# A change to a kernel

A Trainium2 kernel in Tile. Each change is traced through the code before it is run; then its result is given, and at the end why.

## The inputs

From the reference program:

~~~python
D_MODEL = 1024
BATCH = 1
SEQ = 1024
DEPTH = 2
GRID_W = 64
CTX_LEN = 256
N_MIXERS = 3
Q_BLOCK = 128
ROPE_THETA = 10000.0
LN_EPS = 1e-5
RMS_EPS = 1e-6
D_FF = 4 * D_MODEL
MLA_HEADS = 8
MLA_Q_RANK = 512
MLA_KV_RANK = 256
MLA_NOPE = 128
MLA_ROPE = 64
MLA_V = 128
NA_HEADS = 16
NA_HEAD_DIM = D_MODEL // NA_HEADS
NA_WIN_ROWS = 8
NA_WIN_COLS = 16
GQA_HEAD_DIM = 128
GQA_Q_HEADS = D_MODEL // GQA_HEAD_DIM
GQA_KV_HEADS = GQA_Q_HEADS // 4
GQA_GROUP = GQA_Q_HEADS // GQA_KV_HEADS
kernel_name = "hybrid_mla_na_gqa_dit_trunk"
_drawn_inputs = setup_inputs
def setup_inputs(seed: int = 0) -> dict:
    key = jax.random.key(seed)
    ks = iter(jax.random.split(key, 32))
    beta = (8.0 * DEPTH) ** -0.25
    n_a = len(range(0, DEPTH, N_MIXERS))
    n_b = len(range(1, DEPTH, N_MIXERS))
    n_c = len(range(2, DEPTH, N_MIXERS))
    D = D_MODEL
    def nrm(shape, s=1.0):
        return jax.random.normal(next(ks), shape, jnp.float32) * s
    def w(shape, fan_in, g=1.0):
        return nrm(shape, g * fan_in ** -0.5)
    def gain(shape):
        return 1.0 + nrm(shape, 0.05)
    return {
        "x": nrm((BATCH, SEQ, D)),
        "c": nrm((BATCH, D)),
        "ctx": nrm((BATCH, CTX_LEN, D)),
        "c_ctx": nrm((D,)),
        "ada_w": w((DEPTH, D, 6 * D), D),
        "ada_b": nrm((DEPTH, 6 * D), 0.02),
        "ln1_g": gain((DEPTH, D)),
        "ln1_b": nrm((DEPTH, D), 0.02),
        "ln2_g": gain((DEPTH, D)),
        "ln2_b": nrm((DEPTH, D), 0.02),
        "mlp_w1": w((DEPTH, D, D_FF), D),
        "mlp_w2": w((DEPTH, D_FF, D), D_FF, beta),
        "mla_w_dq": w((n_a, D, MLA_Q_RANK), D),
        "mla_q_norm": gain((n_a, MLA_Q_RANK)),
        "mla_w_uq": w((n_a, MLA_Q_RANK, MLA_HEADS * (MLA_NOPE + MLA_ROPE)), MLA_Q_RANK),
        "mla_w_dkv": w((n_a, D, MLA_KV_RANK + MLA_ROPE), D),
        "mla_kv_norm": gain((n_a, MLA_KV_RANK)),
        "mla_w_ukv": w((n_a, MLA_KV_RANK, MLA_HEADS * (MLA_NOPE + MLA_V)), MLA_KV_RANK),
        "mla_w_o": w((n_a, MLA_HEADS * MLA_V, D), MLA_HEADS * MLA_V, beta),
        "na_w_qkv": w((n_b, D, 3 * NA_HEADS * NA_HEAD_DIM), D),
        "na_b_qkv": nrm((n_b, 3 * NA_HEADS * NA_HEAD_DIM), 0.02),
        "na_rpb": nrm((n_b, NA_HEADS, 2 * NA_WIN_ROWS - 1, 2 * NA_WIN_COLS - 1), 0.1),
        "na_w_o": w((n_b, NA_HEADS * NA_HEAD_DIM, D), NA_HEADS * NA_HEAD_DIM, beta),
        "gqa_w_qkv": w((n_c, D, (GQA_Q_HEADS + 2 * GQA_KV_HEADS) * GQA_HEAD_DIM), D),
        "gqa_q_norm": gain((n_c, GQA_HEAD_DIM)),
        "gqa_k_norm": gain((n_c, GQA_HEAD_DIM)),
        "gqa_w_o": w((n_c, GQA_Q_HEADS * GQA_HEAD_DIM, D), GQA_Q_HEADS * GQA_HEAD_DIM, beta),
    }
def setup_inputs(seed=0):
    import zlib
    import numpy as np
    out = dict(_drawn_inputs(seed))
    spreads = {}
    factors = {'mla_w_dq': 2.907,
     'mla_q_norm': 8.0,
     'mla_w_uq': 2.906,
     'mla_kv_norm': 8.0,
     'na_b_qkv': 8.0,
     'na_rpb': 22.166}
    for name, (base, spread) in spreads.items():
        noise = np.random.default_rng([zlib.crc32(name.encode()), seed]).standard_normal(out[name].shape)
        drawn = base * np.exp(spread * noise) if base else spread * noise
        out[name] = __import__('jax').numpy.asarray(drawn.astype(out[name].dtype))
    for name, factor in factors.items():
        out[name] = (out[name] * factor).astype(out[name].dtype)
    return out
~~~

## The kernel

This version passes the check below. Parts that the changes do not touch are left out, as marked.

~~~python
import math
from contextlib import ExitStack
import numpy as np
import concourse.bass as bass
import concourse.tile as tile
from concourse import mybir
from concourse.masks import make_identity
F32 = mybir.dt.float32
F32R = mybir.dt.float32r
AF = mybir.ActivationFunctionType
ALU = mybir.AluOpType
AX = mybir.AxisListType.X
PSUM = bass.MemoryType.PSUM
DRAM = bass.MemoryType.DRAM
P = 128
D = 1024
KD = 8
NCTX = 256
NLAT = 1024
NTOK = NCTX + NLAT
GR = [(0, 256), (256, 512), (768, 512)]
ALPHA = math.sqrt(2.0)
LN_EPS = 1e-5
RMS_EPS = 1e-6
H0 = 8
SCALE0 = 192.0 ** -0.5
NFF = 32
NEG = -1e30
def grp_of(t):
    for g, (o, n) in enumerate(GR):
        if o <= t * P < o + n:
            return g, t * P - o
    raise ValueError(t)
class Trunk:
    def __init__(self, tc, ins, out):
        self.tc = tc
        self.nc = tc.nc
        self.a = ins
        self.out = out
    def f(self, ap):
        return ap.bitcast(F32)
    def split_ps(self, hi, lo, ps):
        nc = self.nc
        nc.scalar.copy(hi, ps)
        nc.vector.tensor_tensor(lo, ps, self.f(hi), op=ALU.subtract)
    def split_sb(self, hi, lo, src, hi_eng="act", lo_eng="pool"):
        nc = self.nc
        h = nc.scalar.copy(hi, src) if hi_eng == "act" else nc.vector.tensor_copy(hi, src)
        e = nc.gpsimd if lo_eng == "pool" else nc.vector
        return h, e.tensor_tensor(lo, src, self.f(hi), op=ALU.subtract)
    def mm3(self, out, ah, al, bh, bl, first, last, more=False):
        mm = self.nc.tensor.matmul
        mm(out, lhsT=ah, rhs=bh, start=first, stop=False, skip_group_check=more)
        mm(out, lhsT=ah, rhs=bl, start=False, stop=False, skip_group_check=more)
        return mm(out, lhsT=al, rhs=bh, start=False, stop=last, skip_group_check=more)
    def after(self, f, *ins):
        with ExitStack() as es:
            for i in ins:
                es.enter_context(self.tc.issue_after(i.ins))
            return f()
    def setup(self, es):
        nc, tc, a = self.nc, self.tc, self.a
        cp = es.enter_context(tc.tile_pool(name="const", bufs=1))
        self.cp = cp
        edge = es.enter_context(tc.tile_pool(name="edge", bufs=1, side="right"))
        nc.vector.memset(edge.tile([P, 56], F32, name="edge"), 0.0)
        self.dp = es.enter_context(tc.tile_pool(name="dram", bufs=1, space=DRAM))
        self.wp = es.enter_context(tc.tile_pool(name="wring", bufs=1))
        self.psp = es.enter_context(tc.tile_pool(name="psum", bufs=1, space=PSUM))
        cv = cp.tile([P, KD, 2], F32, name="cv")
        nc.scalar.dma_start(cv, a["cvec"])
        self.ident = cp.tile([P, P], F32, name="ident")
        make_identity(nc, self.ident)
        self.expo = cp.tile([P, 1], F32, name="expo")
        nc.vector.memset(self.expo, -0.5)
        self.sT = cp.tile([P, KD, 32], F32, name="sT")
        nc.vector.memset(self.sT, 0.0)
        e = cp.tile([P, KD, 2], F32, name="cve")
        nc.scalar.activation(e, cv, AF.Exp, scale=-1.0)
# ... lines 80 to 82 left out
        self.mc = [[cp.tile([P, 16, 2], F32, name=f"mc{l}{g}") for g in range(3)] for l in range(2)]
        self.hs = [[cp.tile([P, 2, KD], F32, name=f"hs{i}{v}") for v in range(2 if i != 2 else 1)] for i in range(3)]
        self.grow = [[self.dp.tile([2, D], F32, name=f"grow{l}{i}") for i in range(2)] for l in range(2)]
    def consts(self):
        nc, cp, a = self.nc, self.cp, self.a
        self.cols = cp.tile([P, 4, 2, KD], F32, name="cols")
        nc.sync.dma_start(self.cols, a["lncols"])
        self.bcol = cp.tile([P, 24], F32, name="bcol")
        nc.sync.dma_start(self.bcol, a["bqkv"])
        self.bqs = cp.tile([P, 8], F32, name="bqs")
        nc.vector.tensor_scalar(self.bqs, self.bcol[:, 0:8], 0.125, None, op0=ALU.mult)
    def bank(self, tag, name, shape=(P, 512)):
        return self.psp.tile(list(shape), F32, tag=tag, bufs=2 if tag == "t" else 3, name=name)
    def wload(self, src, shape, nm, hi_eng="act", lo_eng="pool"):
        raw = self.wp.tile(shape, F32, tag="raw", bufs=3, name=f"raw{nm}")
        self.nc.sync.dma_start(raw, src)
        h = self.wp.tile(shape, F32R, tag="wh", bufs=2, name=f"wh{nm}")
        lo = self.wp.tile(shape, F32R, tag="wl", bufs=2, name=f"wl{nm}")
        self.split_sb(h, lo, raw, hi_eng, lo_eng)
        return h, lo
    def mods(self, pool, l, g, early=None):
# ... lines 104 to 106 left out
        if first:
            bias = pool.tile([P, 2, 512], F32, tag="adab", bufs=1, name="adab00")
            nc.scalar.dma_start(bias[0:64], a["adab0"])
        def step(k, hv=0):
# ... lines 111 to 120 left out
            else:
                w = pool.tile([P, 2048], F32, tag="adaw", bufs=2, name=f"adaw{l}{g}{k}")
# ... lines 123 to 127 left out
        def fin(hv=0):
# ... lines 129 to 132 left out
            else:
                both = pool.tile([P, 2, 512], F32, tag="adab", bufs=1, name=f"adab{l}{g}")
# ... lines 135 to 168 left out
    def fold_cols(self, i):
        nc = self.nc
        gcol, bcol = self.cols[:, i, 0, :], self.cols[:, i, 1, :]
        l = 0 if i == 0 else 1
        if i == 1:
            sc, sh = self.mc[1][0][:, 8:16, :], self.mc[1][0][:, 0:8, :]
        else:
            sc, sh = self.mc[l][2][:, 0:8, :], self.mc[l][1][:, 8:16, :]
        for v, t in enumerate(self.hs[i]):
            nc.vector.tensor_tensor(t[:, 0, :], gcol, sc[:, :, v], op=ALU.mult)
            nc.vector.tensor_tensor(t[:, 1, :], bcol, sc[:, :, v], op=ALU.mult)
            nc.vector.tensor_tensor(t[:, 1, :], t[:, 1, :], sh[:, :, v], op=ALU.add)
    def rope(self, pool, out, src, t, nh):
# ... lines 182 to 185 left out
        t1 = pool.tile([P, nh, 64], F32, tag="rp1", bufs=2, name="rp1")
        t2 = pool.tile([P, nh, 64], F32, tag="rp2", bufs=2, name="rp2")
# ... lines 188 to 194 left out
    def rstd(self, out, in_, mul, eps):
        nc = self.nc
        nc.vector.tensor_scalar(out, in_, mul, eps, op0=ALU.mult, op1=ALU.add)
        nc.gpsimd.tensor_tensor(out, out, self.expo, op=ALU.pow)
    def p1(self, es):
        nc, tc, a = self.nc, self.tc, self.a
        ckp = es.enter_context(tc.tile_pool(name="ckp", bufs=1, side="right"))
        self.ck = [[ckp.tile([P, 3, n], F32R, name=f"ck{g}{b}") for b in range(2)] for g, (o, n) in enumerate(GR)]
        with ExitStack() as q:
            cqp = q.enter_context(tc.tile_pool(name="cqp", bufs=1, reuse_waits="tile"))
            self.rc = cqp.tile([P, 8, 64], F32, name="rc")
            self.rs = cqp.tile([P, 8, 64], F32, name="rs")
            qn = cqp.tile([P, 512], F32, name="qn")
            kn = cqp.tile([P, 256], F32, name="kn")
            ap = q.enter_context(tc.tile_pool(name="adap", bufs=1))
            def early(i, hv):
                if hv == 0:
                    return cqp.tile([P, 2, 2, 512], F32, tag=f"cq{1 + i // 2}{i % 2}", bufs=1, name=f"adawe{i}")
                return ap.tile([P, 2, 2, 512], F32, tag="adaw", bufs=2, name=f"adawf{i}")
# ... lines 214 to 216 left out
            self.cq = [[cqp.tile([P, 4, n], F32R, tag=f"cq{g}{b}", bufs=1, name=f"cq{g}{b}") for b in range(2)]
                       for g, (o, n) in enumerate(GR)]
            with ExitStack() as s:
                wp = s.enter_context(tc.tile_pool(name="wdq", bufs=1))
                xrs = []
                def load_x(sg):
                    xr = wp.tile([P, KD, 256], F32, tag="xr", bufs=2, name=f"xr{sg}")
                    nc.sync.dma_start(xr, a["xT"][sg])
                    xrs.append(xr)
                load_x(0)
                wq = []
                for k in range(KD):
                    w = self.wp.tile([P, 832], F32, tag="raw", bufs=3, name=f"wr{k}")
                    ld = nc.sync.dma_start(w, a["wdqkv"][k])
                    h = wp.tile([P, 832], F32R, name=f"wdh{k}")
                    lo = wp.tile([P, 832], F32R, name=f"wdl{k}")
# ... lines 233 to 237 left out
                def later():
                    nc.sync.dma_start(self.rc, a["ropec"])
                    nc.sync.dma_start(self.rs, a["ropes"])
                    nc.sync.dma_start(qn, a["qnorm"].partition_broadcast(P))
                    nc.sync.dma_start(kn, a["kvnorm"].partition_broadcast(P))
                    self.consts()
                self.after(later, ld)
                for sg in range(5):
# ... lines 246 to 253 left out
                    for k in range(KD):
                        nc.vector.tensor_scalar(xr[:, k, :], xr[:, k, :], self.mc[0][0][:, 8 + k, v:v + 1],
                                                self.mc[0][0][:, k, v:v + 1], op0=ALU.mult, op1=ALU.add)
                        h = wp.tile([P, 256], F32R, tag="hh", bufs=9, name=f"hh{sg}{k}")
                        lo = wp.tile([P, 256], F32R, tag="hl", bufs=9, name=f"hl{sg}{k}")
# ... lines 259 to 261 left out
                    for tt in range(2):
# ... lines 263 to 272 left out
                        cqn = wp.tile([P, 4, P], F32, tag="cqn", bufs=2, name=f"cqn{t}")
                        sq = cqn.rearrange("p a b -> p (a b)")
                        st = self.cp.tile([P, 4], F32, tag="st", bufs=3, name=f"st{t}")
# ... lines 276 to 282 left out
                        ckn = wp.tile([P, 384], F32, tag="ckn", bufs=2, name=f"ckn{t}")
# ... lines 284 to 288 left out
                        else:
                            kp = wp.tile([P, 1, 64], F32, tag="kp", bufs=1, name=f"kp{t}")
# ... lines 291 to 304 left out
    def p1b(self):
        nc, tc, a = self.nc, self.tc, self.a
        self.qd = [[self.dp.tile([P, 2, n], F32, name=f"qd{h}_{g}") for g, (o, n) in enumerate(GR)]
                   for h in range(H0)]
        self.qs = [[self.dp.tile([P, n], F32, name=f"qs{h}_{g}") for g, (o, n) in enumerate(GR)]
                   for h in range(H0)]
        with tc.tile_pool(name="p1b", bufs=1, reuse_waits="tile") as sp:
            def pe(hg):
                h, lo = self.wload(a["wuqp"][hg], [P, 4, 256], f"p{hg}")
                for g, (o, n) in enumerate(GR):
                    qr = []
                    for i in range(n // P):
# ... lines 317 to 322 left out
                        r = sp.tile([P, 4, 2, 64], F32, tag="qr", bufs=8, name=f"qr{hg}{t}")
                        if g == 0:
                            nc.scalar.copy(r[:, :, 0, :], pp.rearrange("p (a b) -> p a b", b=64))
                        else:
                            x = sp.tile([P, 4, 64], F32, tag="qx", bufs=2, name=f"qx{hg}{t}")
# ... lines 328 to 331 left out
                    for hh in range(4):
# ... lines 333 to 335 left out
                        st = sp.tile([P, 512], F32R, tag="qst", bufs=2, name=f"qst{hg}{g}{hh}")
# ... lines 337 to 341 left out
            def nope(pr):
                h, lo = self.wload(a["wuqn"][pr], [P, 4, 256], f"n{pr}")
                for h2 in range(2):
                    hs = slice(h2 * P, (h2 + 1) * P)
                    for g, (o, n) in enumerate(GR):
                        pp = self.bank("d", f"pn{pr}{h2}{g}")
                        ch, cl = self.cq[g]
                        for k in range(4):
                            self.mm3(pp[:, 0:n], h[:, k, hs], lo[:, k, hs], ch[:, k, :], cl[:, k, :], k == 0, k == 3)
                        st = sp.tile([P, 2, 512], F32R, tag="qn", bufs=3, name=f"qnn{pr}{h2}{g}")
                        self.split_ps(st[:, 0, 0:n], st[:, 1, 0:n], pp[:, 0:n])
                        nc.scalar.dma_start(self.qd[pr * 2 + h2][g], self.f(st[:, :, 0:n]))
# ... lines 354 to 359 left out
    def attn0(self):
        nc, tc, a = self.nc, self.tc, self.a
        self.od = [self.dp.tile([P, H0, 256], F32, name=f"od{i}") for i in range(5)]
        with ExitStack() as es:
            ap, v0, kp, qp, sp, v1 = (es.enter_context(tc.tile_pool(name=n, bufs=1, reuse_waits="tile"))
                                      for n in ("at0a", "at0v", "at0k", "at0q", "at0", "at0w"))
            def proj(pr):
                wh, wl = self.wload(a["wukv"][pr], [P, 2, 512], f"kv{pr}")
                ks, vs = [[None] * 3, [None] * 3], [None] * 10
                def key(h2, g):
                    n = GR[g][1]
                    hs = slice(h2 * P, (h2 + 1) * P)
                    kh = kp.tile([P, n], F32R, tag=f"kh{g}", bufs=2, name=f"kh{pr}{h2}{g}")
                    kl = kp.tile([P, n], F32R, tag=f"kl{g}", bufs=2, name=f"kl{pr}{h2}{g}")
                    pj = self.bank("u", f"pj{pr}{h2}{g}")
                    ch, cl = self.ck[g]
                    for k in range(2):
                        self.mm3(pj[:, 0:n], wh[:, k, hs], wl[:, k, hs], ch[:, k, :], cl[:, k, :], k == 0, k == 1)
                    self.split_ps(kh, kl, pj[:, 0:n])
                    ks[h2][g] = (kh, kl)
                def val(t):
                    g, off = grp_of(t)
                    vp = v1 if pr % 2 else v0
                    vh = vp.tile([P, 256], F32R, tag="vh", bufs=10, name=f"vh{pr}{t}")
                    vl = vp.tile([P, 256], F32R, tag="vl", bufs=10, name=f"vl{pr}{t}")
                    pj = self.bank("u", f"pv{pr}{t}")
                    ch, cl = self.ck[g]
                    sl = slice(off, off + P)
                    for k in range(2):
                        self.mm3(pj[:, 0:256], ch[:, k, sl], cl[:, k, sl], wh[:, k, 256:512], wl[:, k, 256:512],
# ... lines 390 to 395 left out
            def load_q(h, g):
                n = GR[g][1]
                q = qp.tile([P, 2, 512], F32R, tag="q", bufs=4, name=f"q{h}{g}")
                nc.sync.dma_start(self.f(q[:, :, 0:n]), self.qd[h][g])
                s = qp.tile([P, 512], F32R, tag="qs", bufs=4, name=f"qs{h}{g}")
                nc.sync.dma_start(self.f(s[:, 0:n]), self.qs[h][g])
                return q, s
            def softmax(h, t, q, kt, gks):
                g, off = grp_of(t)
                qq, qst = q
                sl = slice(off, off + P)
                st = sp.tile([P, 6], F32, tag="st", bufs=8, name=f"st{h}{t}")
                p = sp.tile([P, NTOK], F32, tag="p", bufs=5, name=f"p{h}{t}")
# ... lines 409 to 423 left out
                n = sum(GR[gk][1] for gk in gks)
                nc.scalar.activation(p[:, 0:n], p[:, 0:n], AF.Exp, bias=st[:, 3:4], accum_out=st[:, 4:5])
                nc.vector.reciprocal(st[:, 5:6], st[:, 4:5])
                (nc.vector.tensor_scalar(p[:, 0:n], p[:, 0:n], st[:, 5:6], None, op0=ALU.mult) if t % 2 else nc.gpsimd.tensor_tensor(p[:, 0:n], p[:, 0:n], st[:, 5:6].broadcast_to([P, n]), op=ALU.mult))
                return p
            def pv(h, h2, pair, ps_, nb, vs):
                po = self.bank("u", f"po{h}{pair}", (P, 256))
                hs = slice(h2 * P, (h2 + 1) * P)
                for b in range(0, nb, 2):
                    pt = self.bank("t", f"pt{h}{pair}{b}", (P, 2, 2, P))
# ... lines 434 to 437 left out
                    th = sp.tile([P, 2, 256], F32R, tag="th", bufs=6, name=f"th{h}{pair}{b}")
                    tl = sp.tile([P, 2, 256], F32R, tag="tl", bufs=6, name=f"tl{h}{pair}{b}")
                    self.split_ps(th, tl, pt.rearrange("p c i q -> p c (i q)"))
                    for c in range(2):
                        vh, vl = vs[b + c]
                        self.mm3(po, vh[:, hs], vl[:, hs], th[:, c, :], tl[:, c, :], b + c == 0, b + c == nb - 1)
                o = sp.tile([P, 256], F32, tag="o", bufs=2, name=f"o{h}{pair}")
                nc.vector.tensor_copy(o, po)
# ... lines 446 to 478 left out
    def bcast(self, pool, src, nm, tag=None):
        t = pool.tile([P, D], F32, tag=tag or nm, bufs=1, name=nm)
        self.nc.sync.dma_start(t, src.partition_broadcast(P))
        return t
    def normalise(self, pool, t, z, xh, halves=None, parts=1):
        nc = self.nc
        st = self.cp.tile([P, 2, 6], F32, tag="bn", bufs=2, name=f"bn{t}")
# ... lines 486 to 489 left out
        mv = self.cp.tile([P, 4], F32, tag="mv", bufs=2, name=f"mv{t}")
# ... lines 491 to 493 left out
        for c in range(0, D, D // parts):
            nc.scalar.activation(xh[:, c:c + D // parts], z[:, c:c + D // parts], AF.Identity, scale=mv[:, 2:3],
                                 bias=mv[:, 3:4])
    def to_hT(self, pool, tag, xhs, pair, hs, nm):
        nc = self.nc
        g, off = grp_of(pair * 2)
        hT = self.hT_tiles(g, pair, nm)
        for k2 in range(KD // 2):
            pt = self.bank("t", f"ht{nm}{pair}{k2}", (P, 2, 256))
# ... lines 503 to 506 left out
            for c in range(2):
                k = k2 * 2 + c
                tmp = pool.tile([P, tag[1]], F32, tag=tag[0], bufs=3, name=f"htmp{nm}{pair}{k}")[:, 0:256]
                nc.scalar.activation(tmp, pt[:, c, :], AF.Identity, scale=hs[:, 0, k:k + 1], bias=hs[:, 1, k:k + 1])
                h, lo = hT[k]
                self.split_sb(h[:, off:off + 256], lo[:, off:off + 256], tmp, hi_eng="dve", lo_eng="pool" if k % 2 else "dve")
    def to_hF(self, xhs, pair, hs, nm):
        nc = self.nc
        g, off = grp_of(pair * 2)
        if g not in self.hf:
            self.hf[g] = self.hfp.tile([P, KD, GR[g][1]], F32, name=f"hf{nm}{g}")
        for k2 in range(KD // 2):
            pt = self.bank("t", f"ht{nm}{pair}{k2}", (P, 2, 256))
            for c in range(2):
                for i in range(2):
                    k = k2 * 2 + c
                    nc.tensor.transpose(pt[:, c, i * P:(i + 1) * P], xhs[i][:, k * P:(k + 1) * P], self.ident)
            for c in range(2):
                k = k2 * 2 + c
                nc.scalar.activation(self.hf[g][:, k, off:off + 256], pt[:, c, :], AF.Identity,
                                     scale=hs[:, 0, k:k + 1], bias=hs[:, 1, k:k + 1])
    def hT_tiles(self, g, pair, nm):
        n = GR[g][1]
        key = (nm, g)
        pool = self.hp0 if g == 0 else self.hp
        if key not in self.hT:
            self.hT[key] = [tuple(pool.tile([P, n], F32R, tag=f"hT{g}_{k}_{b}", bufs=1, name=f"hT{nm}{g}{k}{b}")
                                  for b in range(2)) for k in range(KD)]
        return self.hT[key]
    def wo(self, l, w_dram, resid, hsi, nm, pools=None):
        nc, tc, a = self.nc, self.tc, self.a
        pairs = list(range(5)) if l == 0 else list(range(1, 5))
        self.x1 = {}
        with ExitStack() as es:
            def pool(n):
                return es.enter_context(tc.tile_pool(name=f"{n}{l}", bufs=1, reuse_waits="tile"))
# ... lines 543 to 546 left out
            def load_w(k):
                wr = self.wp.tile([P, D], F32, tag="raw", bufs=3, name=f"wor{l}{k}")
                nc.sync.dma_start(wr, w_dram[k * P:(k + 1) * P, :])
                h = wp.tile([P, D], F32R, name=f"woh{l}{k}")
                lo = wp.tile([P, D], F32R, name=f"wol{l}{k}")
                self.split_sb(h, lo, wr, lo_eng="pool" if k % 2 else "dve")
                w.append((h, lo))
            def load_o(t):
                pair, i = divmod(t, 2)
                o = self.wp.tile([P, KD, P], F32, tag="raw", bufs=3, name=f"or{l}{t}")
                nc.sync.dma_start(o, self.od[pair][:, :, i * P:(i + 1) * P])
                oh = op.tile([P, KD, P], F32R, tag="oh", bufs=2, name=f"oh{l}{t}")
                ol = op.tile([P, KD, P], F32R, tag="ol", bufs=2, name=f"ol{l}{t}")
                self.split_sb(oh, ol, o, lo_eng="dve")
                return oh, ol
            gates, os_, xs_ = {}, {}, {}
            def load_x(t):
                tag, n = ("xr", 4) if l == 0 else (f"x{t // 2 % 2}", 2)
                x = sp.tile([P, D], F32, tag=tag, bufs=n, name=f"xr{l}{t}")
                nc.sync.dma_start(x, resid(t))
                if l == 1:
                    nc.gpsimd.tensor_tensor(x, x, lg, op=ALU.mult)
                    nc.vector.tensor_tensor(x, x, lb, op=ALU.add)
                return x
# ... lines 571 to 580 left out
            def mm(t, o, pys, k):
                for n in range(2):
                    ns = slice(n * 512, (n + 1) * 512)
                    self.mm3(pys[n], o[0][:, k, :], o[1][:, k, :], w[k][0][:, ns], w[k][1][:, ns],
                             k == 0, k == KD - 1)
            def banks(t):
                return [self.bank("ud"[n], f"py{l}{t}{n}") for n in range(2)]
            for pair in pairs:
# ... lines 589 to 592 left out
                for i in range(2):
# ... lines 594 to 601 left out
                    for n in range(2):
                        ns = slice(n * 512, (n + 1) * 512)
                        ty = sp.tile([P, 512], F32, tag="ty", bufs=1, name=f"ty{l}{t}{n}")
                        nc.vector.tensor_tensor(ty, pys[n], gates[v][:, ns], op=ALU.mult)
# ... lines 606 to 608 left out
                    self.x1[t] = self.dp.tile([P, D], F32, name=f"x1d{l}{t}")
                    nc.scalar.dma_start(self.x1[t], x)
                self.to_hF(xhs, pair, self.hs[hsi][v], nm)
                if pair == 2:
                    next(self.upg)
    def mlp(self, l, first, nm2, hpools=None):
        for _ in self.upg:
            pass
        first.close()
        self.down(l, nm2, hpools)
    def up(self, l, first, front, late):
        nc, tc, a = self.nc, self.tc, self.a
        A, B, T, raws = {}, {}, {}, {}
        NP = NFF // 2
# ... lines 623 to 625 left out
        def blocks(g, names):
            for i, n in enumerate(names):
                blk[n] = self.hf[g][:, i % 2 * 4:i % 2 * 4 + 4]
        def opnd(p, n, tags=None):
            tags = tags or [early.get(n + b, n + b) for b in "hl"]
            A[n] = [(self.up_pool if t in "u0u1u2" else p).tile([P, 4, 512], F32R, tag=t, bufs=1, name=f"{n}{b}{l}")
                    for b, t in zip("hl", tags)]
        def split(n):
            for j in range(0, 4, 2):
                self.split_sb(A[n][0][:, j:j + 2], A[n][1][:, j:j + 2], blk[n][:, j:j + 2], lo_eng="dve")
        def comb(o, x, y, op):
            for j in range(0, 4, 2):
                nc.vector.tensor_tensor(blk[o][:, j:j + 2], blk[x][:, j:j + 2], blk[y][:, j:j + 2], op=op)
        def load(fp, i):
            f = 2 * fp + i
            r = self.wp.tile([P, KD, P], F32, tag="raw", bufs=3, name=f"w1r{l}{f}")
            nc.sync.dma_start(r, a["w1"][l, f])
            raws[fp, i] = r
        def pair(ring, fp, n):
            p, tags = (self.wp, ("wh", "wl")) if ring == "w" else (self.ws, ("th", "tl"))
            return [p.tile([P, KD, P], F32R, tag=t, bufs=2, name=f"{t}{l}{fp}{n}") for t in tags]
        def halves(fp, names, h, lo):
            for i, n in enumerate(names):
                B[fp, n] = (h[:, 4 * i:4 * i + 4], lo[:, 4 * i:4 * i + 4])
        def X(fp, ring="w", eng="pool"):
            h, lo = pair(ring, fp, "x")
            self.split_sb(h, lo, raws[fp, 0], lo_eng=eng)
            halves(fp, ("11", "21"), h, lo)
        def Y(fp, ring="w", eng="pool"):
            h, lo = pair(ring, fp, "y")
            s = slice(0, 8) if l == 0 or fp in plain else slice(4, 8)
            self.split_sb(h[:, s], lo[:, s], raws[fp, 1][:, s], lo_eng=eng)
            halves(fp, ("12", "22"), h, lo)
        def Ta(fp, eng="pool"):
            t = T[fp] = tp.tile([P, KD, P], F32, tag="ta", bufs=1, name=f"ta{l}{fp}")
            r0, r1 = raws[fp, 0], raws[fp, 1]
            nc.vector.tensor_tensor(t[:, 0:4], r1[:, 0:4], r0[:, 0:4], op=ALU.subtract)
            nc.vector.tensor_tensor(t[:, 4:8], r1[:, 4:8], t[:, 0:4], op=ALU.subtract)
            h, lo = pair("s", fp, "a")
            self.split_sb(h, lo, t, lo_eng=eng)
            halves(fp, ("T1", "T2"), h, lo)
        def Tb(fp, eng="pool"):
            t = T.pop(fp)
            r0, r1 = raws[fp, 0], raws[fp, 1]
            nc.vector.tensor_tensor(t[:, 0:4], r1[:, 4:8], r1[:, 0:4], op=ALU.subtract)
            nc.vector.tensor_tensor(t[:, 4:8], r0[:, 4:8], t[:, 4:8], op=ALU.subtract)
            h, lo = pair("s", fp, "b")
            self.split_sb(h, lo, t, lo_eng=eng)
            halves(fp, ("T3", "T4"), h, lo)
        def prod(ps, w, x, first, last):
            for k in range(4):
                self.mm3(ps, w[0][:, k, :], w[1][:, k, :], x[0][:, k, :], x[1][:, k, :],
                         first and k == 0, k == 3, not first)
        def put(u, f, g):
            self.put = nc.scalar.copy(u[:, 0], self.f(u[:, 1]))
            nc.vector.tensor_tensor(u[:, 1], self.f(u[:, 1]), self.f(u[:, 0]), op=ALU.subtract)
            nc.scalar.dma_start(self.ud[f][g], self.f(u))
        def out_tile(n, nm_):
            return ep.tile([P, 2, 512], F32R, tag="uhl", bufs=6, name=f"uhl{nm_}")[:, :, 0:n]
        def from_ps(ps, f, g, u, act=False):
            r = self.f(u[:, 1])
            nc.scalar.activation(r, ps, AF.Relu)
            if act:
                nc.scalar.activation(r, r, AF.Square)
            else:
                nc.vector.scalar_tensor_tensor(r, ps, 0.0, r, op0=ALU.max, op1=ALU.mult)
            put(u, f, g)
        def from_sb(ps, x, f, g, nm_):
            u = out_tile(512, nm_)
            r = self.f(u[:, 1])
            nc.vector.tensor_tensor(r, ps, x, op=ALU.add)
            nc.scalar.activation(r, r, AF.Relu)
            nc.scalar.activation(r, r, AF.Square)
            put(u, f, g)
        blocks(1, ("A11", "A12", "S2", "S4"))
        if l == 0:
            hc = [first.tile([P, KD, 256], F32R, name=f"hc{i}") for i in range(2)]
# ... lines 703 to 719 left out
        with ExitStack() as es:
            ap = es.enter_context(tc.tile_pool(name=f"ma{l}", bufs=1, reuse_waits="tile", side="right" if l else "left"))
            for n in (("px", "S3", "A21", "A22", "S2", "S1", "ev") if l else
                      ("S2", "S1h", "ev", "A21", "A22", "S1", "px")):
                if n == "px":
                    px = ap.tile([P, 512], F32, name=f"p1x{l}")
                elif n == "ev":
                    ev = [ap.tile([P, 4, 512], F32R, tag=t, bufs=1, name=f"ev{l}{t}") for t in ("S4h", "S4l")]
# ... lines 728 to 730 left out
            tp = es.enter_context(tc.tile_pool(name=f"mT{l}", bufs=1, reuse_waits="tile", side="right" if l else "left"))
# ... lines 732 to 739 left out
            def ev_tile(n):
                turn[0] += 1
                return ev[turn[0] % 4][:, :, 0:n]
            pts = {}
            def context(fp, n, u):
                f = 2 * fp + n
                if f not in pts:
                    b = self.bank("t", f"st{fp}", (P, 2, 256))
                    pts[2 * fp], pts[2 * fp + 1] = b[:, 0], b[:, 1]
                for k in range(KD):
                    w = B[fp, ("11", "12")[n] if k < 4 else ("21", "22")[n]]
                    self.mm3(pts[f], w[0][:, k % 4, :], w[1][:, k % 4, :], hc[0][:, k, :], hc[1][:, k, :],
                             k == 0, k == KD - 1)
                from_ps(pts[f], f, 0, u)
            turns = [0]
            def half(fp, n, x):
                q = self.bank("ud"[turns[0] % 2], f"pl{l}{fp}{n}{x}")
                turns[0] += 1
                for i in range(2):
                    prod(q, B[fp, ("11", "21", "12", "22")[2 * n + i]], A[f"A{x}{i + 1}"], i == 0, i == 1)
                from_ps(q, 2 * fp + n, x, ev_tile(512), True)
# ... lines 761 to 795 left out
            ep = es.enter_context(tc.tile_pool(name=f"me{l}", bufs=1, reuse_waits="tile"))
            def ctx(fp, n):
                if l == 0:
                    context(fp, n, out_tile(256, f"x{fp}{n}"))
            def x2(fp, eng="pool"):
                X(fp, eng=eng)
            for fp in range(len(plain), NP):
                f0, f1 = 2 * fp, 2 * fp + 1
                todo = []
                if fp + 1 < NP:
                    for i in range(2):
                        load(fp + 1, i)
                    todo = [lambda f=f: f(fp + 1, "dve") if (l, fp, f) == (0, 1, x2) else f(fp + 1)
                            for f in (Ta, x2, Tb, Y)]
                def step():
                    if todo:
                        todo.pop(0)()
                pa, pb, pc = (self.bank("ud"[fp % 2], f"s{x}{l}{fp}") for x in "abc")
                def sb(n):
                    return ep.tile([P, 512], F32, tag=n, bufs=1, name=f"{n}{l}{fp}")
# ... lines 816 to 846 left out
    def down(self, l, nm2, hpools):
# ... lines 848 to 851 left out
        with ExitStack() as es:
            def pool(n, st=es, **kw):
                return st.enter_context(tc.tile_pool(name=f"{n}{l}", bufs=1, reuse_waits="tile", **kw))
# ... lines 855 to 860 left out
            y = {t: yp.tile([P, D], F32, name=f"y{l}{t}") for p in (pairs[::-1] if l else pairs) for t in (2 * p, 2 * p + 1)}
            gates, aff = {}, []
            def gate(v):
                if v not in gates:
                    gates[v] = self.after(lambda: self.bcast(ep, self.grow[l][1][v], f"g2{l}{v}", f"row{v}"), self.loaded)
                return gates[v]
            def weights(bi, fs):
                ws = []
                for i, f in enumerate(fs):
                    wr = self.wp.tile([P, D], F32, tag="raw", bufs=3, name=f"w2r{l}{f}")
                    nc.sync.dma_start(wr, a["mlp_w2"][l, f * P:(f + 1) * P, :])
                    if l == 1 and bi == len(sizes) - 1:
                        nc.gpsimd.tensor_tensor(wr, wr, gate(0), op=ALU.mult)
                    p, tags, n = (xp, ("xh", "xl"), 4) if bi % 2 else ((self.wp, ("wh", "wl"), 2) if i % 2 else
                                                                      (self.ws, ("th", "tl"), 2))
                    h, lo = (p.tile([P, D], F32R, tag=t, bufs=n, name=f"w2{t}{l}{f}") for t in tags)
                    self.split_sb(h, lo, wr)
                    ws.append((h, lo))
                return ws
            def residual(t):
                if not aff:
                    for n in ("ln1_g", "ln1_b"):
                        x = self.bcast(rp, a[n][l], f"{n}{l}", f"row{len(aff)}")
                        nc.vector.tensor_scalar(x, x, ALPHA, None, op0=ALU.mult)
                        aff.append(x)
                x = ep.tile([P, D], F32, tag="xr", bufs=2, name=f"xa{l}{t}")
                nc.sync.dma_start(x, self.x1[t])
                nc.gpsimd.tensor_tensor(x, x, aff[0], op=ALU.mult)
                nc.gpsimd.tensor_tensor(x, x, aff[1], op=ALU.add)
                self.x1[t] = self.dp.tile([P, D], F32, name=f"x1e{l}{t}")
                nc.scalar.dma_start(self.x1[t], x)
            def prep(t, v):
                x = ep.tile([P, D], F32, tag="xr", bufs=2, name=f"xq{l}{t}")
                nc.sync.dma_start(x, self.x1[t])
                nc.gpsimd.tensor_tensor(y[t], y[t], gate(v), op=ALU.mult)
                nc.vector.tensor_tensor(y[t], y[t], x, op=ALU.add)
            fin, ring = [], [0]
            rest = []
            def closing(t, product):
# ... lines 900 to 905 left out
                mv = self.cp.tile([P, 4], F32, tag="mv", bufs=2, name=f"mv{l}m{t}")
                st = self.cp.tile([P, 2, 6], F32, tag="bn", bufs=2, name=f"bn{l}m{t}")
                for n in range(2):
# ... lines 909 to 912 left out
                    else:
                        m = nc.vector.tensor_tensor_reduce(z[:, ns], py, z[:, ns], scale=1.0, scalar=0.0, op0=ALU.add,
                                                           op1=ALU.add, accum_out=st[:, n, 0:1])
                    if n == 0 and rest:
                        self.after(rest.pop(), m)
                hs = [slice(0, 512), slice(512, D)]
                if t == 9:
                    nc.vector.bn_aggr(mv[:, 0:2], st)
                    self.rstd(mv[:, 2:3], mv[:, 1:2], 1.0, LN_EPS)
                    for c in hs:
                        nc.vector.scalar_tensor_tensor(z[:, c], z[:, c], mv[:, 0:1], fin[0][:, c],
                                                       op0=ALU.subtract, op1=ALU.mult)
                    for c in hs:
                        nc.vector.scalar_tensor_tensor(z[:, c], z[:, c], mv[:, 2:3], fin[1][:, c],
                                                       op0=ALU.mult, op1=ALU.add)
# ... lines 928 to 930 left out
                sq = ep.tile([P, D], F32, tag="sq", bufs=1, name=f"sq{t}")
                nc.scalar.activation(sq, z, AF.Square, bias=mv[:, 0:1], accum_out=mv[:, 1:2])
                def second():
                    x, o = hs
                    self.rstd(mv[:, 2:3], mv[:, 1:2], 1.0 / D, LN_EPS)
                    nc.vector.scalar_tensor_tensor(z[:, x], z[:, x], mv[:, 0:1], fin[0][:, x], op0=ALU.add, op1=ALU.mult)
                    nc.vector.tensor_tensor(mv[:, 3:4], mv[:, 0:1], mv[:, 2:3], op=ALU.mult)
                    nc.scalar.activation(z[:, o], z[:, o], AF.Identity, scale=mv[:, 2:3], bias=mv[:, 3:4])
                    nc.vector.scalar_tensor_tensor(z[:, x], z[:, x], mv[:, 2:3], fin[1][:, x], op0=ALU.mult, op1=ALU.add)
                    nc.gpsimd.tensor_tensor(z[:, o], z[:, o], fin[0][:, o], op=ALU.mult)
                    nc.gpsimd.tensor_tensor(z[:, o], z[:, o], fin[1][:, o], op=ALU.add)
                    nc.scalar.dma_start(dst, z)
                rest.append(second)
            def load(bi, fs, p):
                g, off = grp_of(2 * p)
                u = self.up_pool.tile([P, 4, 2, 256], F32R, tag=f"u{ring[0] % 3}", bufs=1, name=f"ub{l}{bi}{p}")
                ring[0] += 1
                for i, f in enumerate(fs):
                    self.loaded = nc.sync.dma_start(self.f(u[:, i]), self.ud[f][g][:, :, off:off + 256])
                return u
            def products(bi, t, i, u, w2, n):
                ns = slice(n * 512, (n + 1) * 512)
                sl = slice(i * P, (i + 1) * P)
                py = self.bank("ud"[n], f"py{l}{bi}{t}{n}")
                for c, (wh, wl) in enumerate(w2):
                    self.mm3(py, u[:, c, 0, sl], u[:, c, 1, sl], wh[:, ns], wl[:, ns], c == 0, c == len(w2) - 1)
                return py, ns
# ... lines 958 to 965 left out
            for bi, fs in enumerate(blocks):
# ... lines 967 to 972 left out
                for p in pairs:
                    v = 1 if p == 0 else 0
                    u = us.pop(p) if p in us else load(bi, fs, p)
                    for i in range(2):
# ... lines 977 to 980 left out
                        if final:
                            pys = [products(bi, t, i, u, w2, n) for n in range(2)]
                            def half(n, t=t, pys=pys):
                                py, ns = pys[n]
                                ty = ep.tile([P, 512], F32, tag="r", bufs=2, name=f"ty{l}{t}{n}")
                                nc.vector.tensor_tensor(ty, py, gates[v][:, ns], op=ALU.mult)
                                nc.gpsimd.tensor_tensor(y[t][:, ns], y[t][:, ns], ty, op=ALU.add)
                            self.normalise(ep, f"{l}m{t}", y[t], y[t], half)
                            if t >= 2:
                                self.x2[t] = self.dp.tile([P, D], F32, name=f"x2d{t}")
                                nc.scalar.dma_start(self.x2[t], y[t])
                            if i == 1:
                                self.to_hT(ep, ("htmp", 256), [y[t - 1], y[t]], p, self.hs[1][v], nm2)
                            continue
                        for n in range(2):
# ... lines 996 to 1007 left out
    def attn1(self, nm, last):
        nc, tc, a = self.nc, self.tc, self.a
        self.od = [None] + [self.dp.tile([P, KD, 256], F32, name=f"oe{i}") for i in range(1, 5)]
        hf = (slice(0, 64), slice(64, 128))
        with ExitStack() as es:
            sp, qp, k1, k0, v0, v1 = (es.enter_context(tc.tile_pool(name=n, bufs=1, reuse_waits="tile"))
                                      for n in ("at1", "at1q", "at1k", "at1j", "at1v", "at1w"))
            kp, vp = (k0, k1), (v0, v1)
            def project(p):
                ws, qS = {}, {}
                kS = kp[p % 2].tile([P, 2, NTOK], F32R, tag="kS", bufs=1, name=f"kS{p}")
                vS = vp[p % 2].tile([P, 10, 2, P], F32R, tag="vS", bufs=1, name=f"vS{p}")
                def mm(s, g):
# ... lines 1021 to 1023 left out
                    pj = self.bank("u", f"nj{p}{s}{g}")
                    hT = self.hT[(nm, g)]
                    wh, wl = ws[s]
                    for k in range(KD):
                        if k in (2, 4, 6):
                            yield
                        self.mm3(pj[:, 0:n], wh[:, k, :], wl[:, k, :], hT[k][0], hT[k][1], k == 0, k == KD - 1)
                    tmp = sp.tile([P, 512], F32, tag="jt", bufs=2, name=f"njt{p}{s}{g}")
                    scale, bias = (0.125, self.bqs[:, p:p + 1]) if s == 0 else (1.0, self.bcol[:, s * 8 + p:s * 8 + p + 1])
                    def put(o, d):
                        nc.scalar.activation(o, pj[d, 0:n], AF.Identity, scale=scale, bias=bias[d, :])
                    put(tmp[:, 0:n], slice(0, P))
                    return tmp[:, 0:n], put
                def query(g):
                    x, put = yield from mm(0, g)
                    q = qp.tile([P, 2, 2, 512], F32R, tag="qS", bufs=3, name=f"qS{p}{g}")
                    for b in range(2):
                        d, e = hf[b], hf[1 - b]
                        put(q[d, b, 0, :], d)
                    for b in range(2):
                        d, e = hf[b], hf[1 - b]
                        nc.gpsimd.tensor_tensor(q[d, b, 1, :], x[d, :], self.f(q[d, b, 0, :]), op=ALU.subtract)
                        nc.scalar.copy(q[e, b, 1, :], self.f(q[d, b, 0, :]))
                        nc.vector.tensor_copy(q[e, b, 0, :], self.f(q[d, b, 1, :]))
                    qS[g] = q
                def key(g):
                    o, n = GR[g]
                    x, put = yield from mm(1, g)
                    for b in range(2):
                        put(kS[hf[b], b, o:o + n], hf[b])
                    for b in range(2):
                        d, e = hf[b], hf[1 - b]
                        nc.gpsimd.tensor_tensor(kS[e, b, o:o + n], x[d, :], self.f(kS[d, b, o:o + n]),
                                                op=ALU.subtract)
                def val(g):
                    o, n = GR[g]
                    x, _ = yield from mm(2, g)
                    pt = self.bank("t", f"nvt{p}{g}", (P, 4, P))
                    m = n // P
                    for i in range(m):
                        nc.tensor.transpose(pt[:, i, :], x[:, i * P:(i + 1) * P], self.ident)
                    src = pt[:, 0:m, :].rearrange("p t (h d) -> p t h d", h=2)
                    t0 = o // P
                    vh = vS[:, t0:t0 + m, :, 0:64]
                    nc.scalar.copy(vh, src)
                    nc.vector.tensor_tensor(vS[:, t0:t0 + m, :, 64:128], src, self.f(vh), op=ALU.subtract)
                early = [(key, 0), (key, 1), (query, 1), (key, 2), (val, 0)]
                late = [(val, 1), (val, 2)]
                def pieces(order):
                    for f, g in order:
                        yield from f(g)
                        yield
                return (qS, kS, vS), pieces(early), (pieces(late), pieces([(query, 2)]))
            def load_bias(p, b):
                gm = sp.tile([P, 896], F32, tag="gm", bufs=2, name=f"gm{p}{b}")
                nc.sync.dma_start(gm, a["rpbx"][p * 2 + b])
                return gm
            def lat(j):
                return list(range(max(j - 1, 0), min(j + 1, 7) + 1))
            def slot(i, j):
                return (i - (0 if j < 4 else 3)) * 2 + j % 4
            def softmax(p, b, j, qS, kS, sc, i, gm):
                q = qS[1 + j // 4]
                ql = slice((j % 4) * P, (j % 4 + 1) * P)
                ks = lat(j)
                nl = len(ks) * P
                o = NCTX + ks[0] * P
                mm = nc.tensor.matmul
                st = sp.tile([P, 6], F32, tag="st", bufs=8, name=f"nst{p}{b}{j}")
                pp = sp.tile([P, 640], F32, tag="pp", bufs=4, name=f"pp{p}{b}{j}")
# ... lines 1094 to 1097 left out
                go = 384 if j == 0 else (640 if j == 7 else 0)
                nc.vector.tensor_tensor_reduce(pp[:, 256:256 + nl], sl[:, 0:nl], gm[:, go:go + nl], scale=1.0,
                                               scalar=-3e38, op0=ALU.add, op1=ALU.max, accum_out=st[:, 0:1])
                nc.vector.tensor_scalar(pp[:, 0:256], sc[:, i, :], 1.0, None, op0=ALU.mult, op1=ALU.max,
                                        accum_out=st[:, 1:2])
                nc.vector.tensor_reduce(st[:, 2:3], st[:, 0:2], axis=AX, op=ALU.max, negate=True)
                n = 256 + nl
                nc.scalar.activation(pp[:, 0:n], pp[:, 0:n], AF.Exp, bias=st[:, 2:3], accum_out=st[:, 3:4])
                nc.vector.reciprocal(st[:, 4:5], st[:, 3:4])
                if p == 7 and j % 2:
                    nc.gpsimd.tensor_tensor(pp[:, 0:n], pp[:, 0:n], st[:, 4:5].broadcast_to([P, n]), op=ALU.mult)
                else:
                    nc.vector.tensor_scalar(pp[:, 0:n], pp[:, 0:n], st[:, 4:5], None, op0=ALU.mult)
                return pp
            def scores(p, half, b, pi, cur, gm):
                qS, kS, vS = cur
                sc = self.bank("d", f"sc{p}{half}{b}{pi}", (P, 2, 256))
                return [softmax(p, b, half * 4 + pi * 2 + i, qS, kS, sc, i, gm) for i in range(2)]
            acc = {}
            def fill():
                def step():
                    while todo and next(todo[0], 0) == 0:
                        todo.pop(0)
                self.after(step, self.mark)
            def transposes(p, half, b, pi, pps):
                nm_ = f"{p}{half}{b}"
                if pi == 0:
                    acc["tc"] = [sp.tile([P, 2, 512], F32R, tag=f"tc{x}", bufs=1, name=f"tc{nm_}{x}")
                                 for x in range(2)]
                    acc["tl"] = [sp.tile([P, 12, P], F32R, tag=f"tl{x}", bufs=1, name=f"tl{nm_}{x}")
# ... lines 1128 to 1133 left out
                fill()
                csl = slice(pi * 256, (pi + 1) * 256)
                self.split_ps(tc_[0][:, :, csl], tc_[1][:, :, csl], pt.rearrange("p c i q -> p c (i q)"))
                for i in range(2):
# ... lines 1138 to 1148 left out
            def values(p, half, b, cur, ot):
# ... lines 1150 to 1167 left out
                to = sp.tile([P, 512], F32, tag="jt", bufs=2, name=f"nto{nm_}")
# ... lines 1169 to 1173 left out
            def drain():
                for _ in todo.pop(0):
                    pass
# ... lines 1177 to 1180 left out
            def finish(p, half, b, pi, pps, cur, late):
                transposes(p, half, b, pi, pps)
                if pi == 1:
                    if half == 0 and b == 0 and todo and todo[0] is late[0]:
                        drain()
                    if b == 0:
                        ots[half] = sp.tile([P, 512], F32, tag="ot", bufs=1, name=f"not{p}{half}")
                    values(p, half, b, cur, ots[half])
# ... lines 1189 to 1212 left out
    def run(self, es):
# ... lines 1214 to 1218 left out
        def pool(st, name, **kw):
            return st.enter_context(tc.tile_pool(name=name, bufs=1, reuse_waits="tile", **kw))
        self.hT = {}
        h, w = ExitStack(), ExitStack()
        def hpools():
            self.hp = pool(h, "hT", side="right")
            self.hp0 = pool(h, "hT0", side="right")
        def front(l):
            self.ud = [[self.dp.tile([P, 2, n], F32, name=f"ud{l}_{f}_{g}") for g, (o, n) in enumerate(GR)]
# ... lines 1228 to 1230 left out
            def late():
                self.ws = pool(st, f"ws{l}")
                self.up_pool = pool(st, f"mu{l}")
# ... lines 1234 to 1244 left out
        def last():
            h.close()
            box.extend(pool(w, n, side="right") for n in ("wow1", "woo1", "wog1"))
# ... lines 1248 to 1253 left out
def layout(i):
# ... lines 1255 to 1294 left out
    def index(kts, j):
        kr = np.tile(qr, len(kts))
        kc = np.concatenate([8 * kt + qc for kt in kts])
        cc = 8 * j + qc
        cs = np.clip(cc - 8, 0, 48)
        ok = (kr[None] >= rs[:, None]) & (kr[None] < rs[:, None] + 8)
        ok &= (kc[None] >= cs[:, None]) & (kc[None] < cs[:, None] + 16)
        dr = kr[None] - qr[:, None] + 7
        dc = np.clip(kc[None] - cc[:, None] + 15, 0, 30)
        return np.where(ok, dr * 31 + dc, 15 * 31)
# ... lines 1305 to 1308 left out
def kernel(**inputs):
# ... lines 1310 to 1314 left out
    aps = {k: nc.dram_tensor("in_" + k, v.shape, F32, kind="ExternalInput").ap() for k, v in arrays.items()}
    out = nc.dram_tensor("out_0", (NLAT, D), F32, kind="ExternalOutput").ap()
# ... lines 1317 to 1324 left out
~~~

## The check

Each version is built for the chip and then run in the instruction-level simulator with its race detector on. The run must end, and the outputs must be finite and agree with the reference within bounds. A version can fail by a data race, a semaphore race, a deadlock, NaN or inf, wrong values, a read of memory that it has not written, or a refusal by the build. The simulator fills memory that was never written with NaN and refuses most reads of bytes that still belong to an earlier tile. Tile gives a tile its slot at its first write; tiles of one tag take their slots in the order in which the code first writes them, while other ready work may be reordered; a deadlock over slots is found when the kernel is built.

## Change 1, to the kernel above

~~~diff
--- before.py
+++ after.py
@@ -931,7 +931,7 @@
                 sq = ep.tile([P, D], F32, tag="sq", bufs=1, name=f"sq{t}")
                 nc.scalar.activation(sq, z, AF.Square, bias=mv[:, 0:1], accum_out=mv[:, 1:2])
                 def second():
-                    x, o = hs
+                    x, o = hs if t < 8 else (slice(0, 768), slice(768, D))
                     self.rstd(mv[:, 2:3], mv[:, 1:2], 1.0 / D, LN_EPS)
                     nc.vector.scalar_tensor_tensor(z[:, x], z[:, x], mv[:, 0:1], fin[0][:, x], op0=ALU.add, op1=ALU.mult)
                     nc.vector.tensor_tensor(mv[:, 3:4], mv[:, 0:1], mv[:, 2:3], op=ALU.mult)
@@ -1031,6 +1031,9 @@
                     tmp = sp.tile([P, 512], F32, tag="jt", bufs=2, name=f"njt{p}{s}{g}")
                     scale, bias = (0.125, self.bqs[:, p:p + 1]) if s == 0 else (1.0, self.bcol[:, s * 8 + p:s * 8 + p + 1])
                     def put(o, d):
+                        if p == 0:
+                            nc.vector.tensor_copy(o, tmp[d, 0:n])
+                            return
                         nc.scalar.activation(o, pj[d, 0:n], AF.Identity, scale=scale, bias=bias[d, :])
                     put(tmp[:, 0:n], slice(0, P))
                     return tmp[:, 0:n], put
~~~

### Trace

1. The diff has two hunks.
   - Hunk 1 is in `closing`, inside `second()`. `x, o = hs` becomes `hs if t < 8 else (slice(0, 768), slice(768, D))`. It touches the column ranges of `z`, `fin[0]` and `fin[1]` (SBUF, [128, 1024] fp32). No tag, tile or bank changes.
   - Hunk 2 is in `project(p)`, inside `mm`. The local `put(o, d)` gains a branch for `p == 0` that issues `nc.vector.tensor_copy(o, tmp[d, 0:n])` and returns before the ScalarE activation that reads `pj`. It touches `tmp` (tag "jt", bufs=2, pool `at1`), and the slices of `qS` and `kS` that `query` and `key` pass as `o`.

2. Hunk 1, values of `t`. For t < 8 the split stays 0:512 and 512:1024. For t = 9 the printed branch `if t == 9:` runs its own form over `hs`. Its end lies in omitted lines 928 to 930, so whether it returns there is not shown. For t = 8 the split is 0:768 and 768:1024. Is any column missed or doubled? 768 + 256 = 1024, disjoint and complete.

3. Hunk 1, arithmetic at t = 8. Columns in `x` get `(z + mv0) * fin[0]`, then `* mv2 + fin[1]` on VectorE. Columns in `o` get `z * mv2 + mv3` with mv3 = mv0 * mv2, then `* fin[0] + fin[1]`. Both equal `(z + mv0) * mv2 * fin[0] + fin[1]`, so moving the border changes only rounding. `hs` itself is not rebound: `x, o` are locals of `second`, and `t` is the argument of `closing`. Does `dma_start(dst, z)` still follow every write? It reads the whole of `z` after both ranges in program order, and the dependencies Tile tracks on `z` cover both. Hunk 1 closes.

4. Hunk 2, legality. The copy is VectorE, SBUF to SBUF, with `tmp[d, 0:n]` as source. For d = `hf[1]` both input and output start at partition 64. The output is fp32 or F32R. VectorE may read and write SBUF, so no engine rule is broken. The closure names `tmp`, `p` and `n` are bound before `put` is called.

5. Hunk 2, first trip by hand. `early` begins with `(key, 0)`. With p = 0, `key(0)` runs `x, put = yield from mm(1, 0)`, with GR[0] = (0, 256), so n = 256. Eight `mm3` groups, k = 0 to 7, fill `pj[:, 0:256]`. Then `tmp = sp.tile([P, 512], F32, tag="jt", bufs=2, ...)` only names a new tile and writes no byte. Then comes `put(tmp[:, 0:n], slice(0, P))`.

6. What does that call do for p = 0? The condition holds, so it issues `tensor_copy(tmp[:, 0:256], tmp[0:128, 0:256])` and returns. The activation from `pj` on the next line is not reached. Who wrote `tmp[:, 0:256]` before this read? Between `sp.tile` and the call there are only the line that chooses `scale, bias` and the definition of `put`. No instruction fills the tile. The copy's source is its own destination, and it is the first access to the tile.

7. Could the slot hold valid data from elsewhere? The pool `at1` opens at `attn1`, and tag "jt" is shared with `nto{nm_}` in `values`. Those tiles belong to attention work that consumes `qS`, `kS` and `vS`, and their bytes would be a different tile's in any case. The slot's bytes either belong to tiles of earlier pools or were never written. Neither is `tmp`'s own data, and a fresh tile name does not inherit contents.

8. Is the fault confined to one call? Middle trip `(query, 1)`, n = 512: the same self-copy on `njt001`, then `put(q[d, b, 0, :], d)` copies that tile into `q`. Last trip, the deferred `(query, 2)`: the same. `val` discards `put` but transposes `x`, which is the same unwritten tile. In every case with p = 0 the projection in `pj` is never read. The scale 0.125 and the bias are also skipped for p = 0. For p = 1 to 7 the original activation runs unchanged.

9. Was the later use meant to be sound? If only the second and third calls had moved to `tmp`, the values would agree, since `tmp` would hold the scaled, biased projection. The first call goes through the same `put`, so that reading fails at its producer.

10. Ordering around the copy. No earlier instruction writes `tmp`, so the copy has no producer to wait for. The read fails on every schedule, because no writer exists to be placed earlier. No wait cycle arises: the self-copy is itself the first write and takes a slot in tag order. The matmul bank `pj` merely goes unread.

11. Weighing. Hunk 1 is equivalent arithmetic. Hunk 2 makes the first `jt` tile of head pair 0 read itself before any write. NaN or wrong scores would only follow after that read, so the forecast is a refused read of unwritten or stale bytes, met at `key(0)` with p = 0.

Verdict before the run: it reads memory that it has not written, or goes out of bounds (chance of passing: 2 in 100).

### Result

The version read memory that it had not written, or went out of bounds.

~~~text
RuntimeError: Attempt to read data for sbuf tensor njt010_15978 (id: 1858) accessed memory that's potentially conflicting with
  - w2th028_14852 (line 876, 
~~~

## Trying a fix

Step 6 found this fault. In the message `njt010` is `tmp` at p = 0, s = 1, g = 0, the `key(0)` call; the stale bytes belong to `w2th028`, a `down` weight tile of l = 0, f = 28, with line 876. The message is cut after that.

~~~diff
--- before.py
+++ after.py
@@ -1036,5 +1036,5 @@
                             return
                         nc.scalar.activation(o, pj[d, 0:n], AF.Identity, scale=scale, bias=bias[d, :])
-                    put(tmp[:, 0:n], slice(0, P))
+                    nc.scalar.activation(tmp[:, 0:n], pj[:, 0:n], AF.Identity, scale=scale, bias=bias)
                     return tmp[:, 0:n], put
                 def query(g):
~~~

The activation now fills all 128 partitions of `tmp` from `pj` with scale and bias, for every p and s. At p = 0 the later copies in `query` and `key` read written data, at equal start partitions; `val` gets its own projection. No tile or slot count changes. The copies free `pj` sooner, but that order follows from tracked accesses. Rounding to F32R on VectorE is already used by `split_sb`. The remaining risk is small. Chance of passing: 95 in 100.

The patched version passed the check.

The run confirms that the ScalarE write into `tmp` gives the copies of `query` and `key` at p = 0 a producer; it was simulated, not run on a chip. The patch cures the fault and keeps both hunks; only the self-copy is given up, and the column border at t = 8 passed together with the rest, untested alone. The printed lines show no other place to mend.

## Why change 1 failed

The deciding rule is the check's: most reads of bytes that still belong to an earlier tile are refused, this copy's among them, and naming a tile writes nothing. Before the change the producer call of `put` read `pj`, so `tmp` was filled before any use.

A chip would be harmed too, by the code alone: the query, key and value tiles of pair 0 would be built from leftover bytes, and their projections in `pj` would never be read (not run).

The trace in hindsight. Step 6 decided it: the same closure serves the producer call. Step 5's trip gives the name that the message prints.

Step 7 left open whether the slot held an earlier pool's bytes or unwritten ones; the message settles it for this tile with a tile from `down`. Step 9 described the sound form, in which only the later calls read `tmp`; the patched version takes it and passes. Step 2 left open whether the branch for `t == 9` returns early, as those lines are left out, and the results do not settle it.

The failing run does not bear on hunk 1. Its harmlessness rests on step 3's algebra and on the patched version, which keeps the new border and passes.

To carry over. When a branch is added inside a helper that both fills a temporary and later copies from it, trace the first call and ask which instruction still writes the temporary before the new branch reads it.
